# A change to a kernel

A Trainium2 kernel in Tile. Each change is traced through the code before it is run; then its result is given, and at the end why.

## The inputs

From the reference program:

~~~python
D_MODEL = 1024
BATCH = 1
SEQ = 512
DEPTH = 1
GRID_W = 64
CTX_LEN = 256
NA_HEADS = 8
NA_HEAD_DIM = 64
NA_WIDTH = NA_HEADS * NA_HEAD_DIM
NA_KH = 8
NA_KW = 16
NA_QB_W = 16
NA_KB_W = NA_QB_W + NA_KW
NA_NCB = GRID_W // NA_QB_W
HG_HEADS = 4
HG_DK = 128
HG_WIDTH = HG_HEADS * HG_DK
HG_CHUNK = 64
MIX_WIDTH = NA_WIDTH + HG_WIDTH
IN_COLS = 3 * NA_WIDTH + 5 * HG_WIDTH
PEER_HEADS = 8
PEER_NKEYS = 128
PEER_EXPERTS = PEER_NKEYS * PEER_NKEYS
PEER_TOPK = 16
PEER_DQ = 256
PEER_BLOCK = 128
N_MOD = 6
EPS = 1e-6
DEPTH_2 = 2
N_MEM = 256
HEAD_DIM = 64
N_MEM_HEADS = 4
MEM_WIDTH = N_MEM_HEADS * HEAD_DIM
CONV_WIDTH = D_MODEL - MEM_WIDTH
CONV_K = 3
N_Q_HEADS = CONV_WIDTH // HEAD_DIM
N_KV_HEADS = 4
GROUP = N_Q_HEADS // N_KV_HEADS
Q_WIDTH = N_Q_HEADS * HEAD_DIM
KV_WIDTH = N_KV_HEADS * HEAD_DIM
A_PROJ = 3 * CONV_WIDTH + MEM_WIDTH
B_PROJ = Q_WIDTH + MEM_WIDTH
WINDOW = 128
BLOCK = 128
REL_BUCKETS = 32
REL_MAX_DIST = 128
N_A = DEPTH_2 // 2
N_B = DEPTH_2 - N_A
def setup_inputs(seed=0):
    out = dict(first_inputs(seed))
    for name, value in second_inputs(seed + 1).items():
        if name != "x":
            out[name + "_2"] = value
    return out
def setup_inputs(seed=0):
    import zlib
    import numpy as np
    out = dict(_drawn_inputs(seed))
    spreads = {}
    factors = {'b_mod': 3.397,
     'norm1': 3.205,
     'na_rpb': 8.0,
     'hg_lb': 3.259,
     'hg_norm': 4.134,
     'kv_norm_2': 6.553,
     'b_sinks_2': 8.0,
     'mem_norm_2': 8.0}
    for name, (base, spread) in spreads.items():
        noise = np.random.default_rng([zlib.crc32(name.encode()), seed]).standard_normal(out[name].shape)
        drawn = base * np.exp(spread * noise) if base else spread * noise
        out[name] = jnp.asarray(drawn.astype(out[name].dtype))
    for name, factor in factors.items():
        out[name] = (out[name] * factor).astype(out[name].dtype)
    return out
~~~

## The kernel

This version passes the check below. Parts that the changes do not touch are left out, as marked.

~~~python
from contextlib import ExitStack
import numpy as np
import concourse.bass as bass
import concourse.tile as tile
from concourse import mybir
F32 = mybir.dt.float32
FR = mybir.dt.float32r
I32 = mybir.dt.int32
U32 = mybir.dt.uint32
AF = mybir.ActivationFunctionType
OP = mybir.AluOpType
AX = mybir.AxisListType
NEG = -1e30
D = 1024
S = 512
C = 256
KC = D // 128
FF = 2816
AHEAD = 64
REST = 4
PACE = (5.1, 7)
GROUP = 4
WBUFS = 4
LAG = 4
STATE = 3.0
POOL_LEVELS = (1, 4)
ATT_LAG = 2
HD = 1.5
HD0 = 2
CTX_AT = 7
EARLY = (2, 3)
PROJ_LAG = -1
MBUFS = 3
LEVELS = (64, 32, 16, 8, 4, 2, 1)
WINDOWS = ((0, 1, 2, 3), (1, 2, 3, 4), (3, 4, 5, 6), (4, 5, 6, 7))
# ... lines 36 to 41 stand in the diff
        try:
            next(gen)
        except StopIteration as e:
            return e.value
def steps(gen, n):
    for _ in range(n):
        yield next(gen)
def weave(*gens):
    at = [[0.0, i, g] for i, g in enumerate(gens)]
    while at:
        cur = min(at, key=lambda x: (x[0], x[1]))
        try:
            cur[0] += next(cur[2])
        except StopIteration:
            at.remove(cur)
def merge(*gens):
    at = [[0.0, i, g] for i, g in enumerate(gens)]
    out = [None] * len(gens)
    while at:
        cur = min(at, key=lambda x: (x[0], x[1]))
        try:
            d = next(cur[2])
            cur[0] += d
            yield d
        except StopIteration as e:
            out[cur[1]] = e.value
            at.remove(cur)
    return out
class Net:
    def __init__(self, ctx, tc, p):
        self.ctx, self.tc, self.nc, self.p = ctx, tc, tc.nc, p
        self.g = ctx.enter_context(tc.tile_pool(name="g", bufs=1))
        self.ps = ctx.enter_context(tc.tile_pool(name="ps", bufs=8, space=bass.MemoryType.PSUM))
        self.sp = ctx.enter_context(tc.tile_pool(name="sp", bufs=4))
        self.open_pools = {}
        self.low = None
        self.finish = None
    def pool(self, name, side="left", bufs=1):
        es = ExitStack()
        pl = es.enter_context(self.tc.tile_pool(name=name, bufs=bufs, side=side, reuse_waits="tile"))
        self.open_pools[name] = es
        return pl
    def after(self, ins):
        return self.tc.issue_after(ins.ins)
    def shut(self, name):
        self.open_pools.pop(name).close()
    def bank(self):
        return self.ps.tile([128, 512], F32, name="bank")
    def rowb(self, src, n):
        return bass.AP(tensor=src.tensor, offset=src.offset, ap=[[0, 128], [1, n]])
    def mm(self, out, a, b, start, stop):
        return self.nc.tensor.matmul(out, a, b, start=start, stop=stop)
    def mm2(self, out, a, b, start, stop):
        for i in range(2):
            self.mm(out[i * 64:i * 64 + 64], a[:, i * 64:i * 64 + 64], b, start, stop)
    def split(self, pool, src, shape, name, low=None, bufs=None):
        kw = {"bufs": bufs} if bufs else {}
        hi = pool.tile(shape, FR, name=name + "h", **kw)
        self.nc.scalar.activation(hi, src, AF.Copy)
        lo = pool.tile(shape, FR, name=name + "l", **kw)
        (low or self.nc.vector).tensor_tensor(out=lo, in0=src, in1=hi, op=OP.subtract)
        return hi, lo
    def rows2(self, src, k0, c0, n):
        w = self.st.tile([128, 2, 512], F32, name="w", bufs=WBUFS)
        self.nc.sync.dma_start(w[:, :, :n], src[k0 * 128:(k0 + 2) * 128, c0:c0 + n].rearrange("(k p) c -> p k c", p=128))
        return w
    def weights(self, src, k0, c0, n):
        w = self.rows2(src, k0, c0, n)
        hi = self.st.tile([128, 2, 512], FR, name="wh")
        lo = self.st.tile([128, 2, 512], FR, name="wl")
        self.nc.scalar.activation(hi[:, :, :n], w[:, :, :n], AF.Copy)
        (self.low or self.nc.vector).tensor_tensor(out=lo[:, :, :n], in0=w[:, :, :n], in1=hi[:, :, :n], op=OP.subtract)
        return hi, lo
    def proj(self, src, c0, n, moves=(), stats=(), nk=KC):
        bt = [[self.bank() for _ in moves] for _ in range(n // 128)] if moves else []
        bn = [self.bank() for _ in stats]
        for k0 in range(0, nk, 2):
            wh, wl = self.weights(src, k0, c0, n)
            for kk in range(2):
                k = k0 + kk
# ... lines 122 to 133 left out
            yield 6 * (len(bn) * n + n // 128 * sum(hh[0].free_size() for hh, _ in moves)) / 2400
# ... lines 135 to 174 left out
    def unit_rows(self, pool, tiles, eps, ss=None):
# ... lines 176 to 192 left out
    def unit(self, t, eps, bufs=2):
# ... lines 194 to 262 left out
        w = self.st.tile([128, D], F32, name="w", bufs=WBUFS)
        r0 = j * D + n * 128
        nc.sync.dma_start(w, self.p['wmt'][r0:r0 + 128])
        scr = self.mp.tile([128, D], F32, name="mscr")
        nc.vector.scalar_tensor_tensor(scr, w, 1.0, self.crow, op0=OP.mult, op1=OP.mult, accum_out=out)
        nc.vector.tensor_tensor(out=out, in0=out, in1=self.bm[:, j * KC + n:j * KC + n + 1], op=OP.add)
    def mod_load(self, pl, n):
        w = pl.tile([128, KC, 256], F32, name="wm", bufs=MBUFS)
        self.nc.sync.dma_start(w, self.p['wms'][n])
        return w
    def mod_rows(self, pl, w):
        b = self.bank()
        for k in range(KC):
            q = k % 4 * 32
            self.mm(b[q:q + 32, :256], self.ct[:, k], w[:, k], k < 4, k >= 4)
        r = pl.tile([128, 256], F32, name="mr", bufs=4)
        self.nc.scalar.copy(r, b[:, :256])
        return r
    def mod_cols(self, m, n, r):
        b = self.bank()
        for j in range(2):
            self.mm(b[:, 2 * j:2 * j + 2], r[:, j * 128:(j + 1) * 128], self.sel, True, True)
        self.nc.vector.tensor_tensor(out=m[:, n], in0=b[:, :4].rearrange("p (j i) -> p j i", j=2),
                                     in1=self.bm[:, n:n + KC + 1:KC].unsqueeze(2).to_broadcast([128, 2, 2]), op=OP.add)
    def gain_of(self, vec, scale, j, name):
        o = self.g.tile([128, KC], F32, name=name)
        self.nc.vector.scalar_tensor_tensor(o, scale[:, :, j], 1.0, self.gains[:, vec], op0=OP.add, op1=OP.mult)
        return o
    def rows_of(self, vec, name, pool):
        nc = self.nc
        o = pool.tile([128, D], F32, name=name)
        for h in range(2):
            b = self.bank()
            for q in range(4):
                k = h * 4 + q
                dg = pool.tile([128, 128], F32, name="dg", bufs=2)
                nc.vector.tensor_scalar(dg, self.ident, vec[:, k, 0:1], None, op0=OP.mult)
                self.mm(b[:, q * 128:(q + 1) * 128], self.ones, dg, True, True)
            nc.vector.tensor_copy(o[:, h * 512:(h + 1) * 512], b)
        return o
    def mixer(self):
        y = self.pool("y")
        self.Y = y.tile([128, 4, 512], F32, name="Y")
        self.open_stream()
        pj = self.pool("pj")
        hh = pj.tile([128, KC, C + S], FR, name="hh")
        hl = pj.tile([128, KC, C + S], FR, name="hl")
        self.project_setup(pj, hh, hl)
        first = self.proj(self.p['win'], 0, 512, [self.xs])
        for n in self.mix_norm(hh, hl):
            if n > PROJ_LAG and (n - PROJ_LAG) % 2 == 0:
                next(first)
        m = self.pool("mixf", "right")
        self.F = m.tile([128, 2, 6, 512], F32, name="F")
        self.mixn = m = self.pool("mixn", "right")
        self.q2 = m.tile([128, 8, S], FR, name="q2")
        self.k2 = m.tile([128, 8, S + C], FR, name="k2")
        self.ql = m.tile([128, 4, S], FR, name="ql")
        self.V = m.tile([128, 9, 512], F32, name="V")
        weave(self.project_na(first), self.late_mods())
        with self.after(self.last_v):
            self.lower_bounds()
        self.shut("mp")
        na = self.pool("na", "right")
        weave(self.project_f(), self.na_tiles(na))
        self.shut("na")
        self.shut("mixn")
        self.load_bounds()
        with self.after(self.last_exp):
            self.gates()
        m = self.pool("mixi", "right")
        self.I = m.tile([128, 6, 512], F32, name="I")
        self.G = m.tile([128, 4, 512], F32, name="G")
        self.hq = m.tile([128, 4, S], F32, name="hq")
        run(self.project_q())
        self.shut("lbt")
        run(self.project_g())
        hg = self.pool("hg", "right")
        kv = []
        values = self.project_i()
# ... lines 343 to 352 stand in the diff
        with self.after(after):
            return self.nc.scalar.preload_act_table_set("natural_log_exp_and_others")
    def lower_bounds(self):
        nc = self.nc
        x = self.mp.tile([128, 2, 8], F32, name="lbx")
        nc.scalar.dma_start(x, self.p['lb'].rearrange("(i p c) -> p i c", i=2, c=8))
        m = self.mp.tile([128, 2, 8], F32, name="lbm")
        nc.vector.tensor_tensor(out=m[:, 0], in0=x[:, 0], in1=x[:, 1], op=OP.max)
        nc.vector.tensor_tensor(out=x, in0=x, in1=m[:, 0:1].to_broadcast([128, 2, 8]), op=OP.subtract)
        nc.scalar.activation(x, x, AF.Exp)
        nc.vector.tensor_tensor(out=m[:, 0], in0=x[:, 0], in1=x[:, 1], op=OP.add)
        nc.vector.reciprocal(m[:, 0], m[:, 0])
        nc.vector.tensor_tensor(out=m[:, 0], in0=x[:, 0], in1=m[:, 0], op=OP.mult)
        nc.vector.tensor_scalar(m[:, 1], m[:, 0], -1.0, 1.0, op0=OP.mult, op1=OP.add)
        self.Ld = self.tc.dram_tile([2, 1024], F32, name="Ld")
        nc.scalar.dma_start(self.Ld.rearrange("i (p c) -> p i c", c=8), m)
    def load_bounds(self):
        t = self.pool("lbt")
        self.lb, self.om = (t.tile([128, 2, 512], F32, name=n) for n in ("lb", "om"))
        for i, x in enumerate((self.lb, self.om)):
            self.nc.scalar.dma_start(x.rearrange("p d c -> p (d c)"), self.Ld[i].partition_broadcast(128))
    def gates(self):
        nc = self.nc
        for h in range(2):
            for d in range(2):
                f = self.F[:, d, 3 * h:3 * h + 3]
                self.last_sig = nc.scalar.activation(f, f, AF.Sigmoid)
                nc.vector.tensor_tensor(out=f, in0=f, in1=self.om[:, d:d + 1].to_broadcast([128, 3, 512]), op=OP.mult)
                nc.gpsimd.tensor_tensor(out=f, in0=f, in1=self.lb[:, d:d + 1].to_broadcast([128, 3, 512]), op=OP.add)
    def late_mods(self):
        for j, name in ((2, "gt1"), (3, "sh2"), (4, "sc2"), (5, "gt2")):
            t = self.g.tile([128, KC, 1], F32, name=name)
            setattr(self, name, t)
            for k in range(KC):
                self.mod_chunk(j, t[:, k], k)
                yield 3.0
    def mix_norm(self, hh, hl):
        nc, p = self.nc, self.p
        pl = self.pool("mn", "right")
        raw = pl.tile([128, KC, S], F32, name="raw")
        self.mod1 = m = pl.tile([128, KC, 2, 2], F32, name="m")
        self.gain1 = pl.tile([128, KC, 2], F32, name="a1")
        ctx = [pl.tile([128, D], F32, name=f"cx{i}") for i in range(2)]
        for t in range(4):
            nc.sync.dma_start(self.X[:, t], p['x'][t * 128:(t + 1) * 128])
            if t == 0:
                self.cond_cols()
        rows = []
        for t in range(4):
            x = self.X[:, t]
            xh = pl.tile([128, D], F32, name="xh", bufs=2)
            nc.vector.tensor_scalar(xh, x, self.row_rstd(x, 1e-6, pl), None, op0=OP.mult)
            for q in range(2):
                b = self.bank()
                for k in range(4):
                    c0 = (q * 4 + k) * 128
                    nc.tensor.transpose(b[:, k * 128:(k + 1) * 128], xh[:, c0:c0 + 128], self.ident)
                (nc.vector.tensor_copy if q else nc.scalar.copy)(raw[:, q * 4:q * 4 + 4, t * 128:(t + 1) * 128],
                                                                 b.rearrange("p (k t) -> p k t", k=4))
            if t in EARLY:
                rows.append(self.mod_rows(pl, self.mod_load(pl, len(rows))))
        for n in range(KC + 1):
            if len(rows) <= n < KC:
                rows.append(self.mod_rows(pl, self.mod_load(pl, len(rows))))
            if n == CTX_AT:
                for i in range(2):
                    nc.sync.dma_start(ctx[i], p['ctx'][i * 128:(i + 1) * 128])
                self.cond_row()
            if n:
                self.mod_cols(m, n - 1, rows[n - 1])
                self.mix_chunk(pl, n - 1, 0, raw[:, n - 1], hh, hl)
                yield n - 1
        for i in range(2):
            x = ctx[i]
            nc.vector.tensor_scalar(x, x, self.row_rstd(x, 1e-6, pl), None, op0=OP.mult)
        for k in range(KC):
            b = self.bank()
            for i in range(2):
                nc.tensor.transpose(b[:, i * 128:(i + 1) * 128], ctx[i][:, k * 128:(k + 1) * 128], self.ident)
            self.mix_chunk(pl, k, 1, b[:, :C], hh, hl)
# ... lines 433 to 448 left out
    def project_na(self, first):
# ... lines 450 to 454 left out
        b, _ = yield from first
        for j in range(4):
            x = self.F[:, 0, j]
# ... lines 458 to 464 left out
        for h in range(2):
            b, _ = yield from self.proj(w, 512 + h * 256, 256, [xs, self.cs])
# ... lines 467 to 476 left out
        b, bn = yield from self.proj(w, 1024, 512, [xs], self.nat[:2])
        vT = [self.F[:, 0, j] for j in range(4)]
        for t in range(2):
            nc.vector.tensor_copy(self.V[:, t], bn[t])
        for j in range(4):
            self.last_v = nc.scalar.copy(by_block(vT[j]), by_row(b[j][0]))
        for t in range(7):
            o = self.bank()
            for j in range(4):
                js = slice(j * 128, (j + 1) * 128)
                if t < 4:
                    nc.tensor.transpose(o[:, js], vT[j][:, t * 128:(t + 1) * 128], self.ident)
                else:
                    for i in range(2):
                        k = 2 * t - 7 + i
                        self.mm(o[i * 64:i * 64 + 64, js], vT[j][:, k * 64:(k + 1) * 64], self.ident, True, True)
            nc.vector.tensor_copy(self.V[:, t + 2], o)
    def project_f(self):
        for d in range(2):
            yield from self.by_tiles(2048 + d * 512, self.F[:, d], (self.nc.scalar.copy,) * 3)
    def project_i(self):
        yield from self.by_tiles(3072, self.I, (self.nc.scalar.copy, self.nc.vector.tensor_copy, self.nc.scalar.copy))
    def by_tiles(self, c0, out, copies):
        nc, w = self.nc, self.p['win']
        for h in range(2):
            banks = [self.bank() for _ in range(3)]
            for k0 in range(0, KC, 2):
                wh, wl = self.weights(w, k0, c0 + h * 256, 256)
                for kk in range(2):
                    k = k0 + kk
                    for t, (hh, hl) in enumerate(self.nat):
                        o = banks[t // 2][:, t % 2 * 256:t % 2 * 256 + 256]
                        for i, (x, y) in enumerate(((hh, wh), (hh, wl), (hl, wh))):
                            nc.tensor.matmul(o, x[k], y[:, kk, :256], start=k == 0 and i == 0 and t % 2 == 0,
                                             stop=k == KC - 1 and i == 2, skip_group_check=True)
                yield 3.9
            cols = slice(h * 256, h * 256 + 256)
            for i, b in enumerate(banks):
                copies[i](out[:, 2 * i:2 * i + 2, cols], b.rearrange("p (t c) -> p t c", t=2))
    def project_q(self):
        nc = self.nc
        b, _ = yield from self.proj(self.p['win'], 1536, 512, [self.xs])
        for j in range(4):
            s = self.G[:, j]
            (nc.vector.tensor_copy if j % 2 else nc.scalar.copy)(self.hq[:, j], b[j][0])
            self.last_sig = nc.scalar.activation(s, self.hq[:, j], AF.Sigmoid)
            nc.vector.tensor_tensor(out=self.hq[:, j], in0=self.hq[:, j], in1=s, op=OP.mult)
    def project_g(self):
        nc = self.nc
        _, b = yield from self.proj(self.p['win'], 3584, 512, (), self.nat[2:])
        for t in range(4):
            (nc.vector.tensor_copy if t % 2 else nc.scalar.copy)(self.G[:, t], b[t])
        for t in range(4):
            self.last_sig = nc.scalar.activation(self.I[:, t], self.G[:, t], AF.Sigmoid)
            nc.gpsimd.tensor_tensor(out=self.G[:, t], in0=self.G[:, t], in1=self.I[:, t], op=OP.mult)
    def logs(self, d, t, low=None):
        lf = self.hg.tile([128, 512], F32, name="lf")
        self.nc.scalar.activation(lf, self.F[:, d, t], AF.Ln)
        return self.split(self.hg, lf, [128, 512], "lf", low=low, bufs=2)
    def hg_keys_decayed(self, hg, kv):
        nc, p = self.nc, self.p
        self.hg = hg
        tm = hg.tile([128, 2, 128], FR, name="tm")
        tr = hg.tile([128, 512], F32, name="lf")[:, :256].rearrange("p (d t) -> p d t", d=2)
        nc.scalar.dma_start(tr, p['tri'])
        nc.scalar.copy(tm, tr)
        on = hg.tile([128, 2], FR, name="on")
        nc.scalar.copy(on, self.ones[:, :2])
        self.lm = hg.tile([128, 2, 1024], FR, name="lm")
        for d in range(2):
            for i in range(2):
                x = hg.tile([128, 512], F32, name="kd", bufs=2)
                nc.scalar.dma_start(x, p['lvl'][:, d, i * 512:(i + 1) * 512])
                nc.gpsimd.tensor_copy(self.lm[:, d, i * 512:(i + 1) * 512], x)
        self.msk = hg.tile([128, 7, 128], U32, name="msk")
        nc.scalar.dma_start(self.msk, p['msk'])
        self.St = hg.tile([128, 2, 4, 512], F32, name="St")
        for n, d in STATE_ORDER:
            t = SEQS[d][n]
            lh, ll = self.logs(d, t, nc.gpsimd)
            b = self.bank()
            self.mm(b, tm[:, d], lh, True, False)
            self.mm(b, tm[:, d], ll, False, True)
            kd = self.state(n, d) if n < 4 else hg.tile([128, 512], F32, name="kd", bufs=2)
            nc.scalar.activation(kd, b, AF.Exp)
            nc.vector.scalar_tensor_tensor(kd, self.F[:, d, t], 1.0, kd, op0=OP.subtract, op1=OP.mult, reverse0=True)
            bl = self.bank()
            for h in range(4):
                hs = slice(h * 128, (h + 1) * 128)
                self.mm(bl[:, 2 * h:2 * h + 2], lh[:, hs], on, True, False)
                self.mm(bl[:, 2 * h:2 * h + 2], ll[:, hs], on, False, True)
            dl = hg.tile([128, 8], F32, name="dl", bufs=10)
            self.last_exp = nc.scalar.activation(dl, bl[:, :8], AF.Exp)
            kv.append((kd, dl))
            yield STATE
    def state(self, n, d):
        return self.St[:, d, (3, 0, 1, 2, 3)[n] if d == 0 else (0, 3, 2, 1, 0)[n]]
    def hg_states(self, hg, kv):
        nc = self.nc
        prev = [None, None]
        for (n, d), (kd, dl) in zip(STATE_ORDER, kv):
            t = SEQS[d][n]
            bs = self.bank()
            for h in range(4):
                hs = slice(h * 128, (h + 1) * 128)
                self.mm(bs[:, hs], kd[:, hs], self.I[:, t, hs], True, True)
            dst = self.state(n, d)
            if n == 0:
                nc.vector.tensor_copy(dst, bs)
            else:
                for h in range(4):
                    hs = slice(h * 128, (h + 1) * 128)
# ... lines 589 to 595 stand in the diff
        last = len(units) - 1
        self.ck = {}
        run(self.hg_keys(hc, 0))
# ... lines 599 to 606 stand in the diff
            if i >= 1:
                A = self.hg_pick(ha, banks)
            if i <= last:
                X[i] = self.hg_products(hc, ha, *units[i], E.pop(i))
            else:
                self.shut("hcb")
                self.open_stream()
                wo = self.pool("wo")
                self.gate = self.rows_of(self.gt1, "gt1r", ha)
                self.mix_head(wo)
            if i >= 1:
                self.hg_merge(*units[i - 1], A, X.pop(i - 1)[2])
            if i <= last:
                banks = [self.bank() for _ in range(4)]
                g = [self.hg_scores(hc, *units[i], *X[i], banks)]
                if i + 2 <= last:
                    E[i + 2] = []
                    g.append(self.hg_decays(hc, *units[i + 2], E[i + 2]))
                weave(*g)
                if i % 2 == 0:
                    if i + 2 <= last:
                        keys = self.hg_keys(hc, i // 2 + 1)
                        next(keys)
                elif i + 1 <= last:
                    if i + 3 <= last:
                        self.hg_logs(i // 2 + 2)
                    run(keys)
        self.mix_out(wo)
    def hg_logs(self, c):
        self.ls[c] = [self.logs(d, c + 2) for d in range(2)]
    def hg_keys(self, hc, c):
        nc = self.nc
        k2 = []
        for d in range(2):
            k = hc.tile([128, 512], F32, name="k") if d else self.hg.tile([128, 512], F32, name="kd", bufs=2)
            nc.scalar.activation(k, self.F[:, d, c + 2], AF.Copy, scale=-1.0, bias=1.0)
            k2.append(k)
        yield
        kT = []
        for d, k in enumerate(k2):
            b = self.bank()
            for h in range(4):
                nc.tensor.transpose(b[:, h * 128:(h + 1) * 128], k[:, h * 128:(h + 1) * 128], self.ident)
            kt = hc.tile([128, 4, 128], F32, name=f"kT{d}", bufs=2)
            nc.scalar.copy(kt, b.rearrange("p (h t) -> p h t", h=4))
            kT.append(kt)
        ks = hc.tile([128, 4, 128], F32, name="ks", bufs=2)
        nc.gpsimd.tensor_tensor(out=ks, in0=kT[0], in1=kT[1], op=OP.add)
        self.ck[c] = kT, ks
    def hg_decays(self, hc, c, hp, E):
        nc = self.nc
        ls = self.ls[c]
        yield HD0
        for q in range(2):
            E.append(hc.tile([128, 2, 2, 4, 128], F32, name="E", bufs=4))
            for d in range(2):
                for j in range(2):
                    hs = slice((hp * 2 + j) * 128, (hp * 2 + j + 1) * 128)
                    b = self.bank()
                    for i in range(2):
                        self.mm(b, ls[d][i][:, hs], self.lm[:, d, q * 512:(q + 1) * 512], i == 0, i == 1)
                    self.last_exp = nc.scalar.activation(E[q][:, d, j].rearrange("p l t -> p (l t)"), b, AF.Exp)
                    yield HD
    def hg_products(self, hc, ha, c, hp, E):
        nc = self.nc
        kT = self.ck[c][0]
        KX = hc.tile([128, 2, 7, 128], F32, name="KX", bufs=2)
        QX = hc.tile([128, 2, 7, 128], F32, name="QX", bufs=2)
        q_ = self.hq[:, hp * 2:hp * 2 + 2, c * 128:(c + 1) * 128]
        for l, w in enumerate(LEVELS):
            def half(ap, i):
                return ap.rearrange("p j (b i w) -> p j b i w", i=2, w=w)[:, :, :, i]
            for d in range(2):
                e = E[l // 4][:, d, :, l % 4]
                kt = kT[d][:, hp * 2:hp * 2 + 2]
                one, two = (nc.vector, nc.gpsimd) if l in POOL_LEVELS else (nc.vector, nc.vector)
                one.tensor_tensor(out=half(KX[:, :, l], d), in0=half(e, d), in1=half(kt, d), op=OP.mult)
                two.tensor_tensor(out=half(QX[:, :, l], 1 - d), in0=half(e, 1 - d), in1=half(q_, 1 - d), op=OP.mult)
        qi = ha.tile([128, 2, 2, 128], F32, name="qi", bufs=2)
        nc.gpsimd.tensor_tensor(out=qi, in0=E[1][:, :, :, 3], in1=q_.unsqueeze(1).to_broadcast([128, 2, 2, 128]),
                                op=OP.mult)
        return KX, QX, qi
    def hg_scores(self, hc, c, hp, KX, QX, qi, banks):
        ks = self.ck[c][1]
        q_ = self.hq[:, hp * 2:hp * 2 + 2, c * 128:(c + 1) * 128]
        for n, l in enumerate((7, 0, 1, 2, 3, 4, 5, 6)):
# ... lines 693 to 696 left out
            yield 0.43
# ... lines 698 to 706 left out
    def hg_merge(self, c, hp, A, qi):
# ... lines 708 to 718 left out
        sq = self.hg.tile([128, 512], F32, name="kd", bufs=2)
# ... lines 720 to 729 left out
    def na_tiles(self, na):
# ... lines 731 to 733 left out
        for i in range(len(heads) + 2):
            if i < len(heads):
                P[i] = self.na_scores(na, *heads[i], out)
            yield 1.2
# ... lines 738 to 741 left out
            yield 0.7
# ... lines 743 to 810 left out
    def mix_out(self, wo):
        for k in range(4, 8):
            self.mix_t(k)
        for name in ("hg", "mixi", "mixf"):
# ... lines 815 to 839 left out
    def out_rows(self, w, yh, yl, parts, then, gate=None, nk=KC, first=None):
        st = self.tokens(yh, yl)
        self.ss = self.sp.tile([128, 4, 2], F32, name="ssx")
        for t, b in enumerate(run(first or self.proj(w, 0, 512, (), st, nk))[1]):
            self.add_rows(t, 0, b, gate)
        banks = [self.bank() for _ in range(4)]
        held = []
# ... lines 847 to 872 left out
    def peer(self):
# ... lines 874 to 892 left out
        with self.tc.manual_schedule(engines={mybir.EngineType.PE}):
            weave(self.route(pq, sc), steps(ahead, AHEAD - REST))
        self.shut("pq")
        self.shut("psc")
        run(ahead)
# ... lines 898 to 940 left out
    def queries(self, mv, first):
# ... lines 942 to 950 left out
        for c, n in ((2, 2), (4, 4), (8, 4), (12, 4)):
# ... lines 952 to 955 left out
            keep(c, [b for b, in run(self.proj(p['wq'], c * 128, n * 128, [mv]))[0]])
# ... lines 957 to 969 left out
    def route(self, pq, sc):
# ... lines 971 to 974 left out
        for t in range(5):
# ... lines 976 to 980 left out
            cur = (yield from merge(*gens))[0]
# ... lines 982 to 988 left out
    def topk(self, pq, sc, io):
# ... lines 990 to 992 left out
        for h in range(8):
            for c in range(2):
                tmp = pq.tile([128, 128], F32, name="tmp", bufs=2)
                self.top16(m1[:, h, c], i1[:, h, c], sc[:, h * 2 + c], tmp)
                yield 1.0
# ... lines 998 to 1011 left out
        yield 2.7
        top = pq.tile([128, 8, 16], F32, name="top")
        pos = pq.tile([128, 8, 16], U32, name="pos")
        for h in range(8):
            tmp = pq.tile([128, 128], F32, name="tmp", bufs=2)
            self.top16(top[:, h], pos[:, h], cand[:, h], tmp[:, :50])
            yield 0.6
# ... lines 1019 to 1021 left out
        for h in range(8):
# ... lines 1023 to 1027 left out
            yield 2.7
# ... lines 1029 to 1045 left out
        yield 2.5
        return e1, e2, g.rearrange("p h k -> p (h k)")
    def spread(self, pq, t, e1, e2, g, io):
# ... lines 1049 to 1058 left out
        for q in range(4):
            W = pq.tile([128, 128, 32], F32, name="W", bufs=2)
            for r in range(8):
# ... lines 1062 to 1072 left out
                yield 1.65
# ... lines 1074 to 1100 left out
    def ahead(self, pool, mv):
        for e in range(AHEAD):
            a = self.hidden(pool, e, mv, self.nc.gpsimd)
            self.nc.scalar.dma_start(self.Ad[e], a)
            yield PACE[self.spreading]
# ... lines 1106 to 1167 left out
    def memory_kv(self, i):
        nc, p = self.nc, self.p
        b, _ = run(self.proj(p['wmem'][i], 0, 256, self.mem_mv))
        for j in range(2):
            nc.scalar.copy(self.mk[:, i, j], b[j][0][:, :C])
        _, b = run(self.proj(p['wmem'][i], 256, 256, (), self.mem_st))
# ... lines 1174 to 1186 left out
    def attention(self, pool, units):
        P, T, lag = {}, {}, ATT_LAG
        for i in range(len(units) + lag + 1):
            if i < len(units):
                P[i] = self.att_probs(pool, *units[i]())
            yield 1.4
            if lag <= i < len(units) + lag:
# ... lines 1194 to 1197 left out
            yield 0.8
# ... lines 1199 to 1251 left out
    def conv_layer(self, la, xp):
# ... lines 1253 to 1266 left out
        state = {}
        def getter(t):
            def get():
                if t not in state:
                    bo = self.bank()
                    sm = self.sp.tile([128, 4], F32, name="sm4")
                    state[t] = (bo, sm, lambda: self.normalize(ym[t].rearrange("p (h d) -> p h d", h=4), bo[:, :256], sm, 4))
                return state[t]
            return get
        units = [self.mem_unit(0, t, hp, qm, getter(t)) for t in range(4) for hp in range(2)]
        weave(self.conv(la, mv, cw, yh, yl), self.attention(la, units))
# ... lines 1278 to 1280 left out
    def conv(self, la, mv, cw, yh, yl):
        nc, p = self.nc, self.p
        for j in range(6):
            b, _ = yield from self.proj(p['awin'], j * 384, 384, mv)
# ... lines 1285 to 1296 left out
    def band_layer(self, la):
# ... lines 1298 to 1311 left out
        _, b = run(self.proj(p['wkv'], 256, 256, (), st[0]))
        for t in range(4):
            nc.scalar.copy(V[:, t], b[t][:, :256])
        def queries(g):
            b, _ = yield from self.proj(p['bwq'], g * 256, 256, mv)
            for j in range(2):
                nc.scalar.activation(q[g * 2 + j], b[j][0], AF.Copy, scale=0.125)
        run(queries(0))
        nc.vector.tensor_scalar(sk, sk, -1.0, None, op0=OP.mult)
        state = {}
        def get(t, g):
            if (t, g) not in state:
                state[t, g] = self.bank(), self.sp.tile([128, 4], F32, name="sm4")
            return state[t, g]
        def done(t, g):
            bo, sums = state.pop((t, g))
# ... lines 1328 to 1367 left out
        units = [band_unit(t, g, hp) for g in range(3) for t in range(4) for hp in range(2)]
        units += [self.mem_unit(1, t, hp, q[6:], lambda t=t: get(t, 3) + (lambda: done(t, 3),))
                  for t in range(4) for hp in range(2)]
        att = self.attention(la, units)
        for g in range(3):
            weave(queries(g + 1), steps(att, 16))
        self.shut("kq")
        run(steps(att, 2 * ATT_LAG + 2))
# ... lines 1376 to 1379 left out
        def head():
            for k in range(6):
                self.to_t(ys, slice(k * 128, (k + 1) * 128), yh[:, k], yl[:, k])
                yield 0.9
            yield from steps(first, 3)
        weave(head(), att)
# ... lines 1386 to 1389 left out
    def ffn(self, i):
        nc, p = self.nc, self.p
        lf = self.pool("lf")
# ... lines 1393 to 1397 left out
        b += [x for x, in run(self.proj(p['wgu'][i], 256, 256, mv))[0]]
        for g in range(11):
            if g:
                b = [x for x, in run(self.proj(p['wgu'][i], g * 512, 512, mv))[0]]
# ... lines 1402 to 1509 left out
def kernel(**inputs):
    import concourse.bacc as bacc
    from concourse.bass_utils import run_bass_kernel_spmd
# ... lines 1513 to 1527 left out
~~~

## The check

Each version is built for the chip and then run in the instruction-level simulator with its race detector on. The run must end, and the outputs must be finite and agree with the reference within bounds. A version can fail by a data race, a semaphore race, a deadlock, NaN or inf, wrong values, a read of memory that it has not written, or a refusal by the build. The simulator fills memory that was never written with NaN and refuses most reads of bytes that still belong to an earlier tile. Tile gives a tile its slot at its first write; tiles of one tag take their slots in the order in which the code first writes them, while other ready work may be reordered; a deadlock over slots is found when the kernel is built.

## Change 1, to the kernel above

~~~diff
--- before.py
+++ after.py
@@ -36,6 +36,7 @@
 QLO = lambda nc: nc.gpsimd
 SEQS = ([0, 1, 2, 3, 4], [1, 0, 5, 4, 3])
 STATE_ORDER = [(n, d) for n in range(5) for d in range(2)]
+ST2 = 1.5
 BIAS_OF = (0, 1, 1, 2)
 def run(gen):
     while True:
@@ -343,10 +344,9 @@
         next(values)
         with self.after(self.log_table(self.last_sig)):
             weave(values, self.hg_keys_decayed(hg, kv))
-        self.hg_states(hg, kv)
         self.shut("pj")
         self.shut("st")
-        self.hg_chunks(hg)
+        self.hg_chunks(hg, kv)
     def open_stream(self, splits=2):
         self.st = self.pool("st", bufs=splits)
     def log_table(self, after):
@@ -589,7 +589,8 @@
                     nc.vector.scalar_tensor_tensor(dst[:, hs], prev[d][:, hs], dl[:, 2 * h:2 * h + 1], bs[:, hs],
                                                    op0=OP.mult, op1=OP.add)
             prev[d] = dst
-    def hg_chunks(self, hg):
+            yield ST2
+    def hg_chunks(self, hg, kv):
         ha = self.pool("hca")
         hc = self.pool("hcb")
         units = [(c, hp) for c in range(4) for hp in range(2)]
@@ -599,8 +600,10 @@
         self.ls = {}
         self.hg_logs(0)
         E = {0: [], 1: []}
-        for i in range(2):
-            run(self.hg_decays(hc, *units[i], E[i]))
+        def decays():
+            for i in range(2):
+                yield from self.hg_decays(hc, *units[i], E[i])
+        weave(self.hg_states(hg, kv), decays())
         X = {}
         self.hg_logs(1)
         for i in range(last + 2):
~~~

### Trace

1. The diff, hunk by hunk.
   - Hunk 1 adds the constant `ST2 = 1.5`. No memory is touched.
   - Hunk 2 drops the call `self.hg_states(hg, kv)` that stood between the weave of `hg_keys_decayed` and the two shuts. It passes `kv` to `hg_chunks`. The shuts of `pj` and `st` now come before any state work.
   - Hunk 3 adds `yield ST2` at the end of each trip of `hg_states`, which makes it a generator, and gives `hg_chunks` a `kv` parameter. Touched: tag `bank`, tiles `kd`, `dl`, `St`, `I`.
   - Hunk 4 replaces the plain loop over `hg_decays` by a generator `decays()` woven with `hg_states`. Touched: tags `bank` and `E`, tiles `ls`, `lm`.

2. Python mechanics. `weave` calls `next` on each generator and adds the yielded number to a float. `hg_states` yields 1.5 for ten trips; `hg_decays` yields `HD0` = 2 and then `HD` = 1.5 eight times per unit, for two units. All are numbers. `ST2` is a module constant defined before use, and `kv` is the list filled with ten pairs by `kv.append((kd, dl))`. `E` is defined before `decays()` is called. This closes.

3. Does closing `pj` and `st` first take away something that `hg_states` reads? Its operands are `kd[:, hs]` and `dl` (pool `hg`, or `St` in `hg`), `self.I` (pool `mixi`) and banks from `ps`. None sits in `pj` or `st`. `hg` and `mixi` are shut only in `mix_out`, by `for name in ("hg", "mixi", "mixf")`. This closes.

4. Does the weave exceed the `E` slots? `E.append(hc.tile(... name="E", bufs=4))` runs for q = 0, 1 in two units, four tiles for four slots, with no reuse yet. The `dl` tag has `bufs=10` and exactly ten tiles, so the later reads find them in place. This closes.

5. What happens to `St` when the states come later? For d = 0, `state` maps n = 0..4 to slices 3, 0, 1, 2, 3; for d = 1 to 0, 3, 2, 1, 0. The decayed keys of n = 0..3 lie in those slices, and each trip overwrites its own slice after the matmuls that read it. At n = 4, d = 0 the destination is slice 3, whose earlier content is the n = 0 state, already consumed by n = 1. The keys of n = 4 do not fit in `St`, so they go elsewhere: `kd = self.state(n, d) if n < 4 else hg.tile([128, 512], F32, name="kd", bufs=2)`. The order within `hg_states` is unchanged, so `St` closes. The two separate `kd` tiles need their own step.

6. Who holds the two `kd` slots when `hg_chunks` begins? The writers of tag `kd` in pool `hg`, in code order, are:
   - four `lvl` staging tiles (d = 0, 1 by i = 0, 1), each read by one `nc.gpsimd.tensor_copy`;
   - the key tile of (n = 4, d = 0);
   - the key tile of (n = 4, d = 1).

   With `bufs=2` the last two occupy both slots. Their remaining reader is `self.mm(bs[:, hs], kd[:, hs], self.I[:, t, hs], True, True)` in `hg_states`, trips 9 and 10 of ten. Tile frees a tile after all its accessors, so neither slot is free until those matmuls have run.

7. Who asks for the next `kd` tile? After the change, `hg_chunks` runs in this order: open `hca` and `hcb`, `run(self.hg_keys(hc, 0))`, `self.hg_logs(0)`, then the weave holding `hg_states`. In `hg_keys`, d = 0 takes `self.hg.tile([128, 512], F32, name="kd", bufs=2)`, and its first write is `nc.scalar.activation(k, self.F[:, d, c + 2], AF.Copy, ...)`. It needs a `kd` slot, the one of (4, 0) or (4, 1). Before the change `hg_states` stood ahead of this in the code. Now the request precedes the only reads that can free the slot.

8. Is this merely a delay? The ScalarE activation could wait while the scheduler places other ready work, such as the matmuls of `hg_states`, which do not read `k`. The question is whether anything forces those matmuls behind `hg_keys`. After its `yield`, `run` drives `hg_keys` on: for d = 0 `b = self.bank()` and then four `nc.tensor.transpose(b[:, ...], k[:, ...], self.ident)`. That bank is first written by a transpose whose source is the waiting `k`. Every matmul of `hg_states` writes a bank from `bs = self.bank()`, the same tag `bank` of pool `ps`. Tiles of one tag get their slots at first write, in the order in which the code writes them. All ten `bs` tiles come after the `hg_keys` bank in the code, so none can be first written before it, however many of the eight slots are free.

9. The chain, link by link:
   - the activation writing `k` (d = 0, c = 0) waits for a `kd` slot;
   - either slot's release waits for the matmuls of (4, 0) or (4, 1) in `hg_states`;
   - those matmuls wait for their `bs` bank, which comes after the `hg_keys` d = 0 bank in tag order;
   - that bank's first write is a transpose of `k`, which waits for the activation.

   The chain returns to its start. Reordering of ready work cannot break it, since every link is a data dependence, a slot release or a tag order. The `d = 1` tile comes from `hc` under name `k` and takes no `kd` slot, but its bank also follows the d = 0 bank, so it is no escape.

10. Could the slot be handed over without waiting, giving a stale read instead? The release depends on all accessors, and the later matmuls are accessors of the old tiles, so Tile does not give the bytes away. The outcome is a wait with no end, not a read of another tile's bytes.

11. Remaining places. `hg_logs(0)` uses `lf`, `lfh` and `lfl`; their earlier readers are matmuls inside `hg_keys_decayed`, coded earlier, so those slots free themselves. The woven `hg_decays` reads `ls[d][i]` and `lm`, both written before, and evacuates each bank by `activation(... b, AF.Exp)` in the same trip. `hg_states` evacuates `bs` by VectorE in its own trip. PSUM banks are separate tiles, so no new bank sharing appears. No operand changes engine or dtype, and no new tile is allocated, so space does not grow.

12. Weighing. One fault was found, and it does not depend on timing: `hg_keys(hc, 0)` claims a third `kd` tile while both `kd` slots hold the n = 4 keys, whose readers now come later and are barred behind `hg_keys` by the order of the `bank` tag. It should be met while the kernel is built, ahead of any value being computed. The forecast is a deadlock over slots.

Verdict before the run: it deadlocks (chance of passing: 4 in 100).

### Result

The version deadlocked.

~~~text
DeadlockException: Deadlock detected!
Tile dg_4889 (needed by I-4890, InstTensorScalarPtr from kernel.py::300) is waiting for a slot of tag 'dg' (without tag= or offset=, a tile's tag is its name) of pool 'hca' (bufs=2); all of that tag's slots are held by dg_4883, dg_4886.
Tile kd_3790 (needed by I-3791, InstActivation from kernel.py::645) is waiting for a slot of tag 'kd' (without tag= or offset=, a tile's tag is its name) of pool 'hg' (bufs=2); all of that tag's slots are held by kd_3742, kd_3765.
Tile k_4074 (needed by I-4075, InstActivation from kernel.py::645) is waiting for a slot of tag 'k' (without tag= or offset=, a tile's tag is its name) of pool 'hcb' (bufs=1); all of that tag's slots are held by k_3792.
Tile lf_3980 (needed by I-3981, InstActivation from kernel.py::534) is waiting for a slot of tag 'lf' (without tag= or offset=, a tile's tag is its name) of pool 'hg' (bufs=1); all of that tag's slots are held by lf_3974.
Tile lfh_3976 (needed by I-3977, InstActivation from kernel.py::101) is waiting for a slot of tag 'lfh' (without tag= or offset=, a tile's tag is its name) of pool 'hg' (bufs=2); all of that tag's slots are held by lfh_3812, lfh_3818.
If the tiles on a line above must be live at the same time, raise bufs= for their tag or give some of them another tag.
  line 1523, in kernel: with tile.TileContext(nc) as tc, ExitStack() as ctx:
~~~

## Trying a fix

Steps 6 to 9 found this fault: the message's kd_3790, needed by I-3791, is the d = 0 tile of `hg_keys(hc, 0)`, and holders kd_3742 and kd_3765 are the two n = 4 keys. The repair tried here puts their readers in `hg_states` ahead of that request.

~~~diff
--- before.py
+++ after.py
@@ -597,5 +597,4 @@
         last = len(units) - 1
         self.ck = {}
-        run(self.hg_keys(hc, 0))
         self.ls = {}
         self.hg_logs(0)
@@ -605,4 +604,5 @@
                 yield from self.hg_decays(hc, *units[i], E[i])
         weave(self.hg_states(hg, kv), decays())
+        run(self.hg_keys(hc, 0))
         X = {}
         self.hg_logs(1)
~~~

The state matmuls now precede both the third `kd` request and its transpose bank, so the n = 4 slots can be released. `self.ck[0]` is still filled before `hg_products` reads it, and `hg_decays` needs only `ls` and `lm`. No tile or slot is added, so space stays as it was. The other waits in the message follow later in the code and should clear. A hidden second fault, perhaps in the unprinted lines, is the remaining risk. Chance of passing: 90 in 100.

The patched version passed the check.

The pass confirms that the cycle is gone and that the other four waits cleared with it. It does not prove each hunk alone, and the patched version was not run on a chip. The patch cures the fault and keeps the weave of states and decays. It gives up the c = 0 key transposes ahead of that weave. A separate tag for the n = 4 keys is another place to mend; it would take more space and is untried.

## Why change 1 failed

The rule that decides the case, stated with the check, is that tiles of one tag are first written in the order in which the code writes them. Each slot then waits for the last accessor of the tile that holds it. The passing code before the change was protected by calling `hg_states` before `hg_chunks`, so the n = 4 keys had their last readers ahead of `hg_keys`.

On a chip. The build stops while the instructions are being ordered, so no program exists and nothing reaches a chip.

The trace in hindsight. The forecast was right. Steps 6 to 9 decided it. The message confirms the `kd` wait and both holders; it does not name `bank`, so that link rests on the stated tag rule.

Step 11 is false in part: "`lf`, `lfh` and `lfl`; their earlier readers are matmuls". `lf` is read by the `AF.Copy` activation and the subtract in `split`; only `lfh` and `lfl` feed matmuls. The outcome is unaffected.

The first result settles step 8's doubt whether the activation is merely delayed. It computed no value behind steps 3 to 5; the patched version, which keeps the states behind the two shuts and in the weave, ran with its outputs within bounds.

To carry over. When a consumer is moved behind another code block, list the tiles that it still has to read. Then check whether that block requests one of their tags with no slot left, and whether the consumer must in turn wait for that block, here because its banks follow the block's bank in tag order, elsewhere through any other shared tag or a data dependence.
